# A change to a kernel

A Trainium2 kernel in Tile. Each change is traced through the code before it is run; then its result is given, and at the end why.

## The reference

~~~python
import math
import jax, jax.numpy as jnp
from jax import lax
import numpy as np
D_MODEL = 2048
BATCH = 1
SEQ = 1024
DEPTH = 1
D_MIX = D_MODEL
SB_HEADS = 8
SB_HEAD_DIM = 128
SB_WIDTH = SB_HEADS * SB_HEAD_DIM
DF_HEADS = 8
DF_QK_DIM = 64
DF_V_DIM = 2 * DF_QK_DIM
DF_WIDTH = DF_HEADS * DF_V_DIM
ROPE_DIM = DF_QK_DIM // 4
ROPE_THETA = 500000.0
PLE_DIM = 256
Q_BLOCK = 128
NORM_EPS = 1e-6
SUBLN_EPS = 1e-5
LAMBDA_STD = 0.1
IN_SIZES = (SB_WIDTH, SB_WIDTH, SB_WIDTH, SB_WIDTH,
            DF_HEADS * 2 * DF_QK_DIM, DF_HEADS * 2 * DF_QK_DIM,
            DF_WIDTH, DF_WIDTH)
IN_COLS = sum(IN_SIZES)
kernel_name = "hybrid_stickbreak_diffattn_ple"
def rmsnorm(x, g, eps=NORM_EPS):
    xf = x.astype(jnp.float32)
    y = xf * lax.rsqrt(jnp.mean(xf * xf, axis=-1, keepdims=True) + eps)
    return (y * g.astype(jnp.float32)).astype(x.dtype)
def partial_rope(x, pos):
    half = ROPE_DIM // 2
    inv_freq = ROPE_THETA ** (-jnp.arange(0, ROPE_DIM, 2, dtype=jnp.float32) / ROPE_DIM)
    ang = pos.astype(jnp.float32)[:, None] * inv_freq[None, :]
    cos = jnp.cos(ang)[:, None, None, :].astype(x.dtype)
    sin = jnp.sin(ang)[:, None, None, :].astype(x.dtype)
    x1 = x[..., :half]
    x2 = x[..., half:ROPE_DIM]
    rot = jnp.concatenate([x1 * cos - x2 * sin, x2 * cos + x1 * sin], axis=-1)
    return jnp.concatenate([rot, x[..., ROPE_DIM:]], axis=-1)
def stick_breaking_attention(q, k, v):
    B, S, H, Dh = q.shape
    nb = S // Q_BLOCK
    scale = Dh ** -0.5
    kpos = jnp.arange(S)
    qb = q.reshape(B, nb, Q_BLOCK, H, Dh).transpose(1, 0, 2, 3, 4)
    def block(args):
        qi, bi = args
        z = jnp.einsum('bqhd,bkhd->bhqk', qi, k).astype(jnp.float32) * scale
        qpos = bi * Q_BLOCK + jnp.arange(Q_BLOCK)
        mask = kpos[None, :] < qpos[:, None]
        log_not_beta = jnp.where(mask, -jax.nn.softplus(z), 0.0)
        later = lax.cumsum(log_not_beta, axis=3, reverse=True) - log_not_beta
        w = jnp.where(mask, jnp.exp(jax.nn.log_sigmoid(z) + later), 0.0)
        return jnp.einsum('bhqk,bkhd->bqhd', w.astype(v.dtype), v)
    out = lax.map(block, (qb, jnp.arange(nb)))
    return out.transpose(1, 0, 2, 3, 4).reshape(B, S, H, Dh)
def differential_attention(q, k, v, lam):
    B, S, H, _, dq = q.shape
    nb = S // Q_BLOCK
    scale = dq ** -0.5
    kpos = jnp.arange(S)
    qb = q.reshape(B, nb, Q_BLOCK, H, 2, dq).transpose(1, 0, 2, 3, 4, 5)
    def block(args):
        qi, bi = args
        s = jnp.einsum('bqhcd,bkhcd->bhcqk', qi, k).astype(jnp.float32) * scale
        qpos = bi * Q_BLOCK + jnp.arange(Q_BLOCK)
        mask = kpos[None, :] <= qpos[:, None]
        pr = jax.nn.softmax(jnp.where(mask, s, -jnp.inf), axis=-1)
        a = pr[:, :, 0] - lam * pr[:, :, 1]
        return jnp.einsum('bhqk,bkhd->bqhd', a.astype(v.dtype), v)
    out = lax.map(block, (qb, jnp.arange(nb)))
    return out.transpose(1, 0, 2, 3, 4).reshape(B, S, H, v.shape[-1])
def setup_inputs(seed: int = 0) -> dict:
    key = jax.random.key(seed)
    ks = jax.random.split(key, 16)
    f32 = jnp.float32
    nrm = lambda k, shape, scale: jax.random.normal(k, shape, f32) * scale
    return {
        "x": nrm(ks[0], (BATCH, SEQ, D_MODEL), 1.0),
        "p": nrm(ks[1], (DEPTH, BATCH, SEQ, PLE_DIM), 1.0),
        "norm_mix_g": 1.0 + nrm(ks[2], (DEPTH, D_MODEL), 0.02),
        "w_in": nrm(ks[3], (DEPTH, D_MODEL, IN_COLS), D_MODEL ** -0.5),
        "lambda_q1": nrm(ks[4], (DEPTH, DF_QK_DIM), LAMBDA_STD),
        "lambda_k1": nrm(ks[5], (DEPTH, DF_QK_DIM), LAMBDA_STD),
        "lambda_q2": nrm(ks[6], (DEPTH, DF_QK_DIM), LAMBDA_STD),
        "lambda_k2": nrm(ks[7], (DEPTH, DF_QK_DIM), LAMBDA_STD),
        "subln_g": 1.0 + nrm(ks[8], (DEPTH, DF_V_DIM), 0.02),
        "w_out": nrm(ks[9], (DEPTH, D_MIX, D_MODEL), D_MIX ** -0.5),
        "norm_ple_g": 1.0 + nrm(ks[10], (DEPTH, D_MODEL), 0.02),
        "w_ple_gate": nrm(ks[11], (DEPTH, D_MODEL, D_MODEL), D_MODEL ** -0.5),
        "w_ple_proj": nrm(ks[12], (DEPTH, PLE_DIM, D_MODEL), PLE_DIM ** -0.5),
        "norm_final_g": 1.0 + nrm(ks[13], (D_MODEL,), 0.02),
    }
def reference(x, p, norm_mix_g, w_in, lambda_q1, lambda_k1, lambda_q2, lambda_k2, subln_g,
              w_out, norm_ple_g, w_ple_gate, w_ple_proj, norm_final_g):
    B, S, _ = x.shape
    pos = jnp.arange(S)
    split_at = [int(v) for v in np.cumsum(IN_SIZES)[:-1]]
    h = x
    for i in range(DEPTH):
        lambda_init = 0.8 - 0.6 * math.exp(-0.3 * i)
        hn = rmsnorm(h, norm_mix_g[i])
        proj = hn @ w_in[i]
        sb_q, sb_k, sb_v, sb_g, df_q, df_k, df_v, df_g = jnp.split(proj, split_at, axis=-1)
        sb_shape = (B, S, SB_HEADS, SB_HEAD_DIM)
        sb_out = stick_breaking_attention(sb_q.reshape(sb_shape), sb_k.reshape(sb_shape),
                                          sb_v.reshape(sb_shape)).reshape(B, S, SB_WIDTH)
        qk_shape = (B, S, DF_HEADS, 2, DF_QK_DIM)
        dq = partial_rope(df_q.reshape(qk_shape), pos)
        dk = partial_rope(df_k.reshape(qk_shape), pos)
        lam = (jnp.exp(jnp.sum(lambda_q1[i] * lambda_k1[i]).astype(jnp.float32))
               - jnp.exp(jnp.sum(lambda_q2[i] * lambda_k2[i]).astype(jnp.float32))
               + lambda_init)
        df_out = differential_attention(dq, dk, df_v.reshape(B, S, DF_HEADS, DF_V_DIM), lam)
        df_out = rmsnorm(df_out, subln_g[i], SUBLN_EPS) * (1.0 - lambda_init)
        df_out = df_out.reshape(B, S, DF_WIDTH)
        mixed = jnp.concatenate([sb_out * jax.nn.silu(sb_g), df_out * jax.nn.silu(df_g)], axis=-1)
        h = h + mixed @ w_out[i]
        gate = jax.nn.sigmoid(rmsnorm(h, norm_ple_g[i]) @ w_ple_gate[i])
        h = h + gate * (p[i] @ w_ple_proj[i])
    return rmsnorm(h, norm_final_g)
_drawn_inputs = setup_inputs
def setup_inputs(seed=0):
    import zlib
    import numpy as np
    out = dict(_drawn_inputs(seed))
    spreads = {}
    factors = {'norm_mix_g': 3.93,
     'lambda_k1': 6.312,
     'lambda_q2': 6.707,
     'subln_g': 69.371,
     'norm_ple_g': 200.0,
     'norm_final_g': 21.283,
     'p': 3.172,
     'w_ple_gate': 4.517,
     'w_ple_proj': 3.175}
    for name, (base, spread) in spreads.items():
        noise = np.random.default_rng([zlib.crc32(name.encode()), seed]).standard_normal(out[name].shape)
        drawn = base * np.exp(spread * noise) if base else spread * noise
        out[name] = __import__('jax').numpy.asarray(drawn.astype(out[name].dtype))
    for name, factor in factors.items():
        out[name] = (out[name] * factor).astype(out[name].dtype)
    return out
~~~

## The kernel

This version passes the check below. Parts that the changes do not touch are left out, as marked.

~~~python
import math
from collections import deque
from contextlib import ExitStack
from functools import partial
import numpy as np
import concourse.bass as bass
import concourse.tile as tile
from concourse import mybir
from concourse import bacc as _bacc
from concourse.bass_utils import run_bass_kernel_spmd
F32 = mybir.dt.float32
F32R = mybir.dt.float32r
BF16 = mybir.dt.bfloat16
U16 = mybir.dt.uint16
AF = mybir.ActivationFunctionType
ALU = mybir.AluOpType
AX = mybir.AxisListType
P = 128
D = 2048
S = 1024
HALF = 512
NK = D // P
H = 8
SB_SCALE = 128.0 ** -0.5
DF_SCALE = 64.0 ** -0.5
ORDER = [hd for j in range(8) for hd in (H + j, j)]
NVG = 2 * H
EARLY = ORDER[-2:]
KT = [2 * pc + k2 + 8 * kh for pc in range(4) for k2 in range(2) for kh in range(2)]
EPS = 1e-6
SUB_EPS = 1e-5
PRIO = 300
GVT = 1, 2, 3, 4, 5, 6, 7, 8, 14, 15, 16, 17
# ... lines 34 to 54 stand in the diff
LAM0 = 0.8 - 0.6 * math.exp(0.0)
NEG = -1.0e30
def build(nc, tc, ap):
    with ExitStack() as ctx:
        _body(ctx, nc, tc, ap)
def _body(ctx, nc, tc, ap):
    PSUM = bass.MemoryType.PSUM
    const = ctx.enter_context(tc.tile_pool(name="const", bufs=1))
    xp = ctx.enter_context(tc.tile_pool(name="xp", bufs=1))
    wp = ctx.enter_context(tc.tile_pool(name="wp", bufs=2))
    ev = ctx.enter_context(tc.tile_pool(name="ev", bufs=1))
    pp = ctx.enter_context(tc.tile_pool(name="pp", bufs=2, space=PSUM))
    dram = ctx.enter_context(tc.tile_pool(name="dram", bufs=1, space=bass.MemoryType.DRAM))
    V, G, A, T = nc.vector, nc.gpsimd, nc.scalar, nc.tensor
    gvec = const.tile([P, 3, NK], F32, name="gvec", tag="gvec")
    A.dma_start(gvec, ap["gvec"])
    ident = const.tile([P, P], F32, name="ident", tag="ident")
    masks = const.tile([P, P], BF16, name="masks", tag="masks")
    subg = const.tile([P, 1], F32, name="subg", tag="subg")
    lamv = ev.tile([P, 4, 64], F32, name="lamv", tag="sm", bufs=5)
    onesr = const.tile([P, P], F32R, name="onesr", tag="onesr")
    ones = onesr.bitcast(F32)
    G.memset(ones, 1.0 / P)
    eps6 = const.tile([P, 1], F32, name="eps6", tag="eps6")
    G.memset(eps6, EPS)
    eps5 = const.tile([P, 1], F32, name="eps5", tag="eps5")
    G.memset(eps5, SUB_EPS)
    lsum = const.tile([P, 2], F32, name="lsum", tag="lsum")
    lam = const.tile([P, 1], F32, name="lam", tag="lam")
    LOGS, SIGS = "natural_log_exp_and_others", "sigmoid_and_others"
    wide = []
    qzs = {}
    nqz = [0]
    def consts_late():
# ... lines 89 to 96 left out
        A.activation(out, ms, AF.Ln, bias=eps_t[:, 0:1], scale=scale)
        A.activation(out, out, AF.Exp, scale=-0.5)
# ... lines 99 to 107 left out
        def add(self, t, eng=G):
            if self.first:
                A.activation(self.acc, t, AF.Square)
                self.first = False
            else:
                s = ev.tile([P, HALF], F32, name="sq", tag=self.sq[0], bufs=self.sq[1])
                A.activation(s, t, AF.Square)
                lastadd[0] = eng.tensor_tensor(self.acc, self.acc, s, op=ALU.add)
# ... lines 116 to 129 left out
    def split_scaled(kt, src, gcol, place=None):
# ... lines 131 to 133 left out
        if gcol is None:
            lastx[0] = A.copy(h, src)
# ... lines 136 to 155 left out
    def wprep(wsrc, pc, half, hd, by_halves=False, raw=None, low=None):
# ... lines 157 to 160 left out
        stored = low is not None
        if not stored:
            low = wp.tile([P, 2, 2, 2, P], F32R, name="wlo", tag="wlo")
        lo = low
# ... lines 165 to 168 left out
        def split(o):
            side.later(1, lambda: A.copy(hi[:, o], raw[:, o]))
            if not stored:
                side.later(side.wlo, partial(lows, o))
# ... lines 173 to 177 left out
        return hi, lo if stored else [lo[:, 0], lo[:, 1]], partial(part, slice(1, 2))
    class Stream:
# ... lines 180 to 195 left out
        def prep(self, **kw):
            if self.raws:
                kw["raw"] = self.raws.popleft()
            if self.lows and self.lows[0][0] == len(self.todo):
                kw["low"] = self.lows.popleft()[1]
# ... lines 201 to 213 left out
    class Side:
# ... lines 215 to 219 left out
        def add(self, steps):
            self.q = sorted(self.q + [(self.now + t, fn) for t, fn in steps], key=lambda e: e[0])
# ... lines 222 to 225 left out
        def later(self, dt, fn):
            if self.written:
                self.add([(dt - 1, fn)])
            else:
                fn()
# ... lines 231 to 233 left out
    side = Side()
# ... lines 235 to 265 left out
    def mixed(half, hd, t):
# ... lines 267 to 278 left out
        if half == 1:
            side.later(TICK["neg"], negated)
# ... lines 281 to 288 left out
    def attention(at, pz, half, hd, q, qz, K, KL, VV, sg, vg, rcol):
        sb = hd < H
        seam = ("mid_" if half else "end_") if hd in ORDER[-2:] else ""
        def tk(nm):
            return TICK.get(seam + nm, TICK[nm])
# ... lines 294 to 304 left out
        def scores(c, rb):
            z = pz.tile([P, S], F32, name="z", tag="z")
            rs = slice(rb * P, rb * P + P)
            for ki, k in enumerate(K):
# ... lines 309 to 314 left out
                elif side_by_side:
                    T.matmul(o, q[:, c, rs], k[:, c, 3 * P:], start=True, stop=True)
                elif sb:
# ... lines 318 to 332 left out
            side.later(tk("sb_stick")[0], masked)
            return z
        def weights(rb, c):
# ... lines 336 to 338 left out
            if sb:
# ... lines 340 to 353 left out
                for dt, fn in zip(tk("sb_stick")[1:], (one, two, three)):
                    side.later(dt, fn)
                return
            def top():
                mx = at.tile([P, 1], F32, name="mx", tag="mx", bufs=8)
                add = wide[0][:, 0:nkey - off]
                if rb == 3:
                    V.tensor_tensor(wide[1][:, 0:P], z[:, 2 * P:3 * P], add[:, 0:P], op=ALU.add)
                    add = wide[1][:, 0:nkey - off]
                V.tensor_tensor_reduce(z[:, vw], z[:, vw], add, -DF_SCALE, 3.0e38, ALU.add, ALU.min, mx)
                side.later(tk("df_soft")[1], partial(one, mx))
            def one(mx):
                et = at.tile([P, S], F32, name="et", tag="pt") if c else row_block("et", rb)
                if c == 0:
                    es[rb, 2] = at.tile([P, 2], F32, name="l", tag="l", bufs=8)
                l = es[rb, 2]
                A.activation(et[:, vw], z[:, vw], AF.Exp, bias=mx[:, 0:1], scale=-1.0, accum_out=l[:, c:c + 1])
                es[rb, c] = et, l[:, c:c + 1]
            def inverse():
                l = es[rb, c][1]
                V.reciprocal(es[rb, 2], es[rb, 2])
                V.tensor_tensor(l, l, lam, op=ALU.mult)
            def two():
                et, l = es[rb, c]
                A.activation(et[:, vw], et[:, vw], AF.Copy, scale=l[:, 0:1])
            def three():
                et, l = es[rb, 1]
                e0, r0 = es[rb, 0]
                V.scalar_tensor_tensor(e0[:, vw], e0[:, vw], r0[:, 0:1], et[:, vw], op0=ALU.mult, op1=ALU.subtract)
                ws[rb] = e0
            side.later(tk("df_soft")[0], top)
            if c:
                side.later(tk("df_inv"), inverse)
                side.later(tk("df_soft")[2], two)
                side.later(tk("df_soft")[3], three)
        def values():
            v = at.tile([P, 2, 4, P], F32R, name="v", tag="v")
            whole = ev.tile([P, 4, P], F32, name="vw", tag="xt", bufs=4)
            words = whole.bitcast(U16).rearrange("p a (b c) -> p a b c", c=2)
# ... lines 393 to 404 stand in the diff
            tp = pp.tile([P, 2, 2 * P], F32, name="tp", tag="t")
            for j in range(2):
                for b in range(2):
                    if g0 + j < 2 * pr + b:
                        continue
                    T.transpose(tp[:, j, b * P:(b + 1) * P], ws[2 * pr + b][:, (g0 + j) * P:(g0 + j + 1) * P], ident)
            wh = at.tile([P, 2, 2 * P], F32R, name="awh", tag="awh")
            wl = at.tile([P, 2, 2 * P], F32R, name="awl", tag="awl")
            with tc.high_priority(offset=PRIO if sb else 0):
                parts(pr, g, tp, wh, wl)
        def parts(pr, g, tp, wh, wl):
            lead = None
            o = slice(0, 2)
            if g == 0:
                lead = at.tile([P, 2, P], F32R, name="lead", tag="lead")
                wjs[pr, g] = [lead, (wh[:, 1, :], wl[:, 1, :])]
                o = slice(1, 2)
            else:
                wjs[pr, g] = [(wh[:, j, :], wl[:, j, :]) for j in range(2)]
            def high():
                if g == 0:
                    A.copy(lead[:, 0], tp[:, 0, 0:P])
                A.copy(wh[:, o, :], tp[:, o, :])
            def low():
                if g == 0:
                    V.tensor_tensor(lead[:, 1], tp[:, 0, 0:P], lead[:, 0].bitcast(F32), op=ALU.subtract)
                V.tensor_tensor(wl[:, o, :], tp[:, o, :], wh[:, o, :].bitcast(F32), op=ALU.subtract)
            side.later(tk("parts")[0], high)
            side.later(tk("parts")[1], low)
        def mix(pr, g):
            if g == 0:
                avs[pr] = pp.tile([P, 4, P], F32, name="av", tag="t")
            av4 = avs[pr]
# ... lines 438 to 460 left out
            side.later(tk("sums")[0], lambda: A.copy(sm[:, 1, :], av4[:, 3, :]))
# ... lines 462 to 467 left out
            side.later(tk("sums")[1], summed)
            if sb or pr == 0:
                return
            def squared():
# ... lines 472 to 476 left out
                A.copy(sqh, sq)
                sqs[0] = both, sq, sqh
            def low():
# ... lines 480 to 483 left out
            side.later(tk("squared")[0], squared)
            side.later(tk("squared")[1], low)
        def norm():
# ... lines 487 to 499 left out
            side.later(TICK["norm"][0], roots)
            side.later(TICK["norm"][1], step)
# ... lines 502 to 504 left out
        def tick(k):
            return TICK[seam + k] if seam else TICK[k]
        gap = tick("gap")[half]
        if sb:
            t0 = tick("turn") + 2 * tick("lag") - 64
            ss, t1, tv = [[t0 - tick("lag") + t] for t in tick("sb_scores")], t0 + tick("sb_turn")[half] - 15, tick("sb_v")
        else:
            t0 = tick("turn") - 32
            ss = [[t0 + t for t in tick("df_scores")[2 * rb:2 * rb + 2]] for rb in range(4)]
            t1, tv = t0 + tick("df_turn")[half], t0 + tick("df_v")
        steps = [(t, partial(weights, rb, c)) for rb, ts in enumerate(ss) for c, t in enumerate(ts)]
        steps.append((tv, values))
        for pr, t, n in ((0, t0, n0), (1, t1, n1)):
            for g in range(n):
                if g:
                    steps.append((t + gap * g, partial(mix, pr, g - 1)))
                steps.append((t + gap * g, partial(turn, pr, g)))
            steps.append((t + gap * n, partial(mix, pr, n - 1)))
        if not sb:
            steps.append((t0 - 21.5, partial(A.preload_act_table_set, LOGS)))
            steps.append((t0 + 12, partial(A.preload_act_table_set, SIGS)))
            if half == 0 and hd == ORDER[-2]:
                steps.append((t0 + tick("df_norm") - 2.1, partial(A.preload_act_table_set, LOGS)))
            steps.append((t0 + tick("df_norm"), norm))
        return steps
    with tc.tile_pool(name="at", bufs=2) as at, tc.tile_pool(name="pz", bufs=2, space=PSUM) as pz:
# ... lines 531 to 547 left out
        class Seven:
            def __init__(self, w, n):
# ... lines 550 to 552 left out
                self.made, self.late, self.slot = [], 0, 0
# ... lines 554 to 556 left out
                self.extra, self.pause, self.ticks, self.chore = (), (), False, None
# ... lines 558 to 565 left out
            def split(self, nm, i, hi, lo, gain=None, raw=None, apart=False):
                raw = lo.bitcast(F32) if raw is None else raw
                if gain is None:
                    A.copy(hi, raw)
                else:
                    A.activation(hi, raw, AF.Copy, scale=gain)
                def low():
# ... lines 573 to 577 left out
                if apart:
                    self.soon.append((self.slot + 1, low))
                else:
                    low()
# ... lines 582 to 593 left out
            def load(self, u, parts=((0, slice(0, 4 * P)), (1, slice(0, 4 * P))), between=None):
# ... lines 595 to 605 left out
                def cast(k=slice(0, 2), f=slice(0, 4 * P)):
                    A.copy(hi[:, k, f], raw[:, k, f])
                    V.tensor_tensor(lo[:, k, f], raw[:, k, f], hi[:, k, f].bitcast(F32), op=ALU.subtract)
                return cast, fetch
            def begin(self):
# ... lines 611 to 614 left out
                for n, (ph, u) in enumerate(self.units):
                    for nm, fn in self.sources(n):
                        self.todo.append(((u, ph, nm), nm == "S4", fn, partial(self.wload, n + 2, 22) if nm == "S4" else None))
            def wload(self, n, *bs):
# ... lines 619 to 624 left out
                elif n < len(self.units):
# ... lines 626 to 655 left out
            def whigh(self):
# ... lines 657 to 668 left out
                else:
                    A.copy(t[:, 0], src)
# ... lines 671 to 686 left out
            def flush(self):
# ... lines 688 to 690 left out
                while self.soon:
                    self.slot += 1
                    self.due()
            def due(self):
                fns = [fn for n, fn in self.soon if n <= self.slot]
                self.soon = [e for e in self.soon if e[0] > self.slot]
                for fn in fns:
                    fn()
            def step(self):
                self.slot += 1
                if self.slot not in self.pause:
                    self.whigh()
                    self.wlow()
                if self.slot in self.extra:
# ... lines 705 to 707 left out
                if self.chore:
                    self.chore(self.slot)
                for _ in range(3 if len(self.xq) > 8 and not self.calm else 2):
                    e = next((e for e in self.xq if e[0] <= self.slot), None)
# ... lines 712 to 781 left out
        todo = deque([partial(split1, 1, i) for i in range(4)])
        todo.insert(2, partial(cast0, *parts[2]))
        todo.append(partial(cast1, *parts[2]))
        for i in range(4):
            todo.extend(combine(i))
            todo.extend(partial(divide, nm, i) for nm in (("S2", "S1", "S4") if i < 2 else ("S2", "S1")))
        todo.extend(partial(divide, "S3", i) for i in range(4))
# ... lines 789 to 793 left out
        for u in range(0, NVG, 2):
            aa = [pp.tile([P, HALF], F32, name="pa", tag="acc", bufs=2) for _ in range(2)]
            for i in range(2):
# ... lines 797 to 800 left out
                A.copy(s1, aa[i])
# ... lines 802 to 818 left out
            for i in range(2):
                gv.product(u + i, 0, "A12", aa[i], False)
                o = ftile()
                A.copy(o, aa[i])
# ... lines 823 to 867 left out
        def load_x(nm, i):
# ... lines 869 to 871 left out
            if src:
# ... lines 873 to 875 left out
                return partial(gv.split, nm, i, hi, lo, gcol(src[1]), raw, True)
            nc.sync.dma_start(lo.bitcast(F32), xcomb_d[("S1", "S2", "S3", "S4").index(nm), i])
            return partial(gv.split, nm, i, hi, lo, gcol(ka) if nm == "S3" else None, None, True)
# ... lines 879 to 887 left out
                    V.tensor_tensor(ssa[hf], ssa[hf], t, op=ALU.add)
            return fn
        X1 = {}
        def load_x1(i):
            kt = KT[8 + i]
            hi = xp.tile([P, HALF], F32R, name=f"xh{kt}", tag=f"xh{kt}")
            lo = xp.tile([P, HALF], F32R, name=f"xl{kt}", tag=f"xl{kt}")
            nc.sync.dma_start(lo.bitcast(F32), h_d[1, kt])
            def fn():
                A.activation(hi, lo.bitcast(F32), AF.Copy, scale=gcol(kt))
                gv.lastx = V.scalar_tensor_tensor(lo, lo.bitcast(F32), gcol(kt), hi.bitcast(F32), op0=ALU.mult, op1=ALU.subtract)
                X1[kt] = hi, lo
            return fn
        def after(u, ph, nm):
            if u < NVG - 1:
                return
            if ph == 0:
                gv.xq.extend((gv.slot + 2, load_x(nm, i)) for i in range(4))
            elif nm in ("S2", "S4"):
                gv.xq.extend((gv.slot + 2, load_x1(i + (4 if nm == "S4" else 0))) for i in range(4))
        gv.after = after
        gv.free = {12: stream.ahead, 21: stream.ahead}
        gv.extra, gv.pause = TICK["gvx"]
        chores = deque()
        for u in range(8):
            chores.extend((ap["w_out"][u, 0, k][:, 0], wout_d[u, k, 0], wout_d[u, k, 1]) for k in range(2))
        for hd in EARLY:
            for pc in range(4):
                chores.extend((ap["w_in"][hd][pc][:, o].rearrange("p a b c -> p (a b c)"), None, wlo_d[hd, pc][:, o].rearrange("p a b c -> p (a b c)")) for o in range(2))
        work, done = [], []
        rows = deque((kt, hf) for kt in range(NK) for hf in (1, 0))
        fetched = deque()
        def chore(slot):
# ... lines 921 to 941 stand in the diff
                V.tensor_tensor(lo, raw, hi.bitcast(F32), op=ALU.subtract)
                done.append(((hi, lo), hi_d, lo_d))
        gv.chore = chore
        prod = gv.prod
        def rest_of(st_, first):
            u, ph, b, c, s1, u2 = st_
            nm, o_, t, hf, blk = ("A22", b, s1, 0, 0) if first else ("S4", c, u2, 1, 1)
            prod(u, ph, nm, o_, False)
            o = ftile()
            V.tensor_tensor(o, o_, t, op=ALU.add)
            if ph and first:
                V.tensor_tensor(o, o, parts_of[u][hf], op=ALU.add)
                finished(o, hf, u)
            else:
                vput(o, ph, hf, blk, u)
        rstds, halves, totals = {}, {}, {}
        def split_sum(hf):
            high, low = halves[hf] = [ev.tile([P, HALF], F32R, name=nm, tag="xt", bufs=4) for nm in ("ssah", "ssal")]
            A.copy(high, ssa[hf])
            V.tensor_tensor(low, ssa[hf], high.bitcast(F32), op=ALU.subtract)
        def total(hf):
            ps = totals[hf] = pp.tile([P, HALF], F32, name="ssps", tag="acc", bufs=2)
            high, low = halves[hf]
            T.matmul(ps, onesr, high, start=True, stop=False)
            T.matmul(ps, onesr, low, start=False, stop=True)
        steps = {}
        def root(hf):
            A.activation(ssa[hf], totals[hf], AF.Ln, bias=eps6[:, 0:1], scale=1.0 / NK)
            A.activation(ssa[hf], ssa[hf], AF.Exp, scale=-0.5)
            rstds[hf] = ssa[hf]
        def refined(hf, i):
            if i == 0:
                steps[hf] = ev.tile([P, HALF], F32, name="nt", tag="xt", bufs=4)
            t, ps, r = steps[hf], totals[hf], ssa[hf]
            if i == 0:
                V.scalar_tensor_tensor(t, ps, EPS * NK, r, op0=ALU.add, op1=ALU.mult)
            elif i == 1:
# ... lines 979 to 989 stand in the diff
                t = at.tile([P, 2, HALF], F32, name="part", tag="qz")
                parts_of[u] = [t[:, i, :] for i in range(2)]
            else:
                parts_of[u] = [ev.tile([P, HALF], F32, name="part", tag="xt", bufs=4) for _ in range(2)]
            for hf in (1, 0):
                nc.sync.dma_start(parts_of[u][hf], vg_d[hf, 0, u])
        def finished(o, hf, u):
            V.tensor_tensor(o, o, ssa[hf], op=ALU.mult)
            planes = parts_of[u][hf].bitcast(U16)
            words = o.bitcast(U16).rearrange("p (a b) -> p a b", b=2)
            def divided():
                for c in range(2):
                    A.copy(planes[:, c * HALF:(c + 1) * HALF], words[:, :, c])
                G.dma_start(vt_d[hf, u], planes)
            gv.soon.append((gv.slot + 1, divided))
        late = deque(partial(divide, "S4", i) for i in (2, 3))
        prev = None
        for ph in range(2):
            for u in range(NVG):
                last = ph == 1 and u == NVG - 1
                early = ph == 0 and u in s1s
                s1 = s1s.pop(u) if early else ev.tile([P, HALF], F32, name="s1", tag="sq", bufs=2)
                if ph:
                    a = pp.tile([P, HALF], F32, name="pa", tag="acc", bufs=2)
                    prod(u, ph, "A11", a, True)
                    A.copy(s1, a)
                    rest_of(prev, True)
                    load_parts(u)
                elif not early:
                    nc.sync.dma_start(s1, vgpart_d[u])
                if ph == 0 and u % 3 == 0 and u < NVG - 1:
                    b, c = [pp.tile([P, HALF], F32, name="pb", tag="acc", bufs=2) for _ in range(2)]
                else:
# ... lines 1023 to 1035 left out
                    prod(u, ph, "S3", b, False)
                    u3 = at.tile([P, HALF], F32, name="u3", tag="sg", bufs=3)
                    V.tensor_tensor(u3, b, s1, op=ALU.add)
                    return u3
                if ph:
                    rest_of(prev, False)
                    p2()
                    if last:
                        u3 = p3()
                        c = pz.tile([P, 2, HALF], F32, name="pc", tag="z")[:, 0, :]
                    prod(u, ph, "S1", c, True)
                else:
                    if prev:
                        rest_of(prev, True)
                    prod(u, ph, "S1", c, True)
                    if prev:
                        rest_of(prev, False)
                if not last:
                    u3 = p3()
                o = ftile()
                V.tensor_tensor(o, c, u3, op=ALU.add)
                vput(o, ph, 0, 1, u)
                prev = u, ph, b, c, s1, u2
                if ph and u < 8:
                    A.dma_start(h_d[1, KT[8 + u]], xsrc(1, KT[8 + u]))
                if ph == 0 and u < 4:
                    one, two = visit(u)
                    gv.xq.extend([(gv.slot + 3, one), (gv.slot + 5, two)])
                if ph == 0 and u in (4, 5, 6):
                    gv.xq.extend((gv.slot + 3, load_x(nm, i)) for i in ((0,), (1,), (2, 3))[u - 4] for nm in ("A11", "A12"))
        rest_of(prev, True)
        stream.prep()
        rest_of(prev, False)
        for i in range(4):
            X1[KT[i]], X1[KT[4 + i]] = gv.XC["A11", i], gv.XC["A12", i]
        side.written = True
        side.add([(t, gv.xq.popleft()[1]) for t in GVT[-len(gv.xq):]])
        rcols = {}
        def rcol_of(hf):
            ps = pp.tile([P, 4], F32, name="rcps", tag="t")
            for j in range(4):
                T.matmul(ps[:, j:j + 1], rstds[hf][:, j * P:j * P + P], ones[:, 0:1], start=True, stop=True)
            def fn():
                for i, c in enumerate((-SB_SCALE, SB_SCALE)):
                    V.tensor_scalar(rcols[hf][:, i, :], ps, c, None, op0=ALU.mult)
            side.later(1, fn)
        def rope_of(hf):
            cs = at.tile([P, 2, HALF], F32, name="cs", tag="cs", bufs=1)
            G.dma_start(cs, ap["rope"][:, :, hf * HALF:hf * HALF + HALF])
            return cs
        def scale_rope(hf, cs):
            (V if hf else G).tensor_tensor(cs, cs, rstds[hf].unsqueeze(1).to_broadcast([P, 2, HALF]), op=ALU.mult)
        for hf in range(2):
            rcols[hf] = const.tile([P, 2, 4], F32, name=f"rcol{hf}", tag=f"rcol{hf}")
        wide.append(ev.tile([P, S], BF16, name="wide", tag="sq", bufs=2))
        G.memset(wide[0][:, P:], 0.0)
        G.dma_start(wide[0][:, 0:P], ap["masks"][:, 1, :])
        wide.append(at.tile([P, 5 * P], F32, name="wide3", tag="st"))
        G.memset(wide[1], 0.0)
        X0 = {}
        def load_x0(kt):
            hi = xp.tile([P, HALF], F32R, name=f"xh{kt}", tag=f"xh{kt}")
            lo = xp.tile([P, HALF], F32R, name=f"xl{kt}", tag=f"xl{kt}")
            nc.sync.dma_start(lo.bitcast(F32), h_d[0, kt])
            def split():
                A.activation(hi, lo.bitcast(F32), AF.Copy, scale=gcol(kt))
                V.scalar_tensor_tensor(lo, lo.bitcast(F32), gcol(kt), hi.bitcast(F32), op0=ALU.mult, op1=ALU.subtract)
                X0[kt] = hi, lo
            return split
        op = Seven(lambda u, ph, k: ap["w_out"][u, ph, k], 8)
        op.lasta = [None, None]
        tw_d = dram.tile([8, 2, P, 2, HALF], F32, name="tw_d", tag="tw_d")
        hcomb_d = dram.tile([4, 8, P, HALF], F32, name="hcomb_d", tag="hcomb_d")
# ... lines 1109 to 1111 left out
        def load_operand(ph, nm, i, eng=nc.sync):
# ... lines 1113 to 1122 left out
            return partial(op.split, nm, i, hi, lo, apart=ph > 0)
# ... lines 1124 to 1131 left out
        def gate_operand(nm, i, eng):
# ... lines 1133 to 1144 left out
            return partial(op.split, "g" + nm, i, hi, lo, gain, apart=True)
        def gate_loads(nm, i0, n=4, eng=nc.sync):
            e = [(op.slot + (3 if nm in ("A11", "A12") else GLAT.get(nm, 2)), gate_operand(nm, i0 + j, eng)) for j in range(n)]
# ... lines 1148 to 1157 left out
        def row_squares(hf, o):
# ... lines 1159 to 1169 left out
            def add():
                V.tensor_tensor(t, t, t0, op=ALU.add)
                add_squares(2 * hf, t)
            op.soon.append((op.slot + 1, add))
# ... lines 1174 to 1177 left out
        def put(o, ph, hf, ch):
            if ph:
                G.dma_start(h_d[hf, ch], o)
                op.soon.append((op.slot + 2, partial(row_squares, hf, o)))
            else:
                G.dma_start(h_d[hf, ch], o, accum_op=ALU.add)
        def after(u, ph, nm):
            if u == 7 and ph == 0:
                op.xq.extend((op.slot + 2, load_operand(1, nm, i)) for i in range(4))
            elif u == 7:
# ... lines 1188 to 1190 left out
        op.after = after
        op.extra = TICK["opx"]
        prod, product, wload, xq = op.prod, op.product, op.wload, op.xq
        def operands(nm, *at_):
            for i, (t0, t1) in enumerate(at_):
                def load(i=i, lag=t1 - t0):
                    side.add([(lag, load_operand(0, nm, i))])
# ... lines 1198 to 1204 left out
        def last_steps():
            for nm in ("A11", "A12", "S2", "S4", "S1", "S3", "A22"):
                operands(nm, *TICK[nm])
            raw, high, low, st, cs_ = (wp, "wraw"), (wp, "whi"), (wp, "wlo"), (at, "st"), (at, "cs")
            ring = raw, raw, cs_, high, low, high, low, raw, raw, cs_, high, low, high, low, st, st
            first_of = [(u + i, k) for u in range(0, 8, 2) for k in range(2) for i in range(2)]
            for (u, k), t0, place in zip(first_of, TICK["wf"], ring):
                weights_first(u, k, t0, *place)
            side.add(zip(TICK["begun"], (begun, op.whigh, led, led, led)))
# ... lines 1214 to 1221 left out
        side.add([(24, partial(scale_rope, 1, cs)), (27, partial(rcol_of, 1)), (29, partial(rcol_of, 0))])
        qzt = at.tile([P, 2, HALF], F32R, name="qz", tag="qz")
        G.memset(qzt.bitcast(F32), 0.0)
        for half in (1, 0):
            X = X0 if half == 0 else X1
            for hd in ORDER:
# ... lines 1228 to 1238 left out
                if half == 1 and hd == ORDER[-1]:
                    def swap(pc):
                        for i, kt in enumerate((pc * 2, pc * 2 + 8, pc * 2 + 1, pc * 2 + 9)):
                            side.add([(TICK["x0"][pc][i], load_x0(kt))])
                    side.add([(8 * pc + TICK["x0_at"][pc], partial(swap, pc)) for pc in range(4)])
# ... lines 1244 to 1256 left out
                if sb:
                    def taken(c, acc=acc, qk=qk, rstd=rstd, store_k=store_k):
                        if c == 0:
                            t = at.tile([P, 2, HALF], F32R, name="q", tag="q")
                            f = f32t("qk")
                            A.copy(f, acc[c])
                        else:
                            t = at.tile([P, 2, HALF + P], F32R, name="k", tag="k")
                            f = f32t("qk")
                            if seam == "mid_":
                                A.copy(f, acc[c])
# ... lines 1268 to 1271 left out
                        def low():
# ... lines 1273 to 1275 left out
                        side.later(TICK["sb_split"][0], lambda: A.copy(t[:, 0, :HALF], f))
                        side.later(TICK["sb_split"][1], low)
                    if half == 0 and hd == ORDER[-1]:
                        last_steps()
                else:
                    def taken(c, acc=acc, qk=qk, store_k=store_k, cs=cs):
# ... lines 1282 to 1288 left out
                        A.copy(f, acc[c])
                        qk[c] = t
                        rows = [(slice(64 * b, 64 * b + 64), slice(64 - 64 * b, 128 - 64 * b)) for b in range(2)]
                        def high():
                            for b, (r, ro) in enumerate(rows):
                                A.copy(t[r, b, :HALF], f[r])
                                if c == 0:
                                    A.copy(other[r, b, :], f[r])
                                else:
                                    A.copy(t[ro, b, :HALF], f[r])
                        def low(b):
                            r, ro = rows[b]
# ... lines 1301 to 1306 left out
                        def ends():
                            for b, (r, ro) in enumerate(rows):
                                for rr in (r, ro):
                                    A.copy(t[rr, b, HALF:], other[r, 0, 3 * P:].bitcast(F32))
                        steps = [lambda: V.stream_shuffle(sw, f, SWAP),
# ... lines 1312 to 1314 left out
                                 high, partial(low, 0), partial(low, 1)] + [ends] * c
                        side.add(zip(TICK[seam + "qk"[c] + "_turn"], steps))
                side.add([(t, partial(taken, c)) for c, t in enumerate(TICK[seam + "taken"])])
# ... lines 1318 to 1321 left out
                if half == 0:
# ... lines 1323 to 1329 left out
                    side.add([(TICK["kv"], load_kv)])
                    K.append(k2)
                    VV.append(v2)
                side.add([(t, fn) for t, fn in zip(TICK["sb_vg" if sb else "df_vg"],
                                                   (load_vg, partial(normed, 1), gate, gated))])
                side.add(attention(at, pz, half, hd, q, qz, K, KL, VV, sg, vg, rcols[half]))
                if half == 1 and hd == ORDER[-2]:
                    cs = rope_of(0)
                    side.add([(TICK["cs"], partial(scale_rope, 0, cs))])
# ... lines 1339 to 1344 left out
        for u in range(0, 8, 2):
            for nm in ("A11", "A12"):
                if nm == "A11":
                    aa = []
                for i in range(2):
# ... lines 1350 to 1354 left out
                    A.copy(o, aa[i])
# ... lines 1356 to 1404 left out
        def second_diffs(u, ks):
# ... lines 1406 to 1418 left out
            op.soon.append((op.slot + 1, store))
            return t2
        gate_weights = []
        for u in range(8):
            for nm in ("A11", "A12"):
                for ks in range(2):
                    gate_weights.append(((u, "g" + nm, ks), False, lambda u=u, nm=nm, ks=ks: raws[u, nm][ks],
                                         partial(first_load, u + 1, nm, ks)))
        for u in range(8):
            for nm in ("S2", "S1", "S4"):
                for ks in range(2):
                    fn = {"S2": partial(second_diffs, u, ks), "S1": lambda u=u, ks=ks: raws[u % 2, ks, 11], "S4": lambda u=u, ks=ks: raws[u % 2, ks, 22]}[nm]
                    gate_weights.append(((u, "g" + nm, ks), nm == "S4", fn, partial(second_hook, u, ks) if nm == "S4" else None))
        for u in range(8):
            for nm in ("S3", "A22"):
                for ks in range(2):
                    gate_weights.append(((u, "g" + nm, ks), False, lambda u=u, nm=nm, ks=ks: raws[u, nm][ks],
                                         partial(last_load, u + 1, nm) if ks else None))
# ... lines 1437 to 1457 left out
        def rest_of(st_, first):
# ... lines 1459 to 1464 left out
            if (ph, hf, ch) == (1, 1, 15):
                hi, lo = op.places(GPLACE["A12"][7], "gA12")
                op.soon.append((op.slot + 1, partial(op.split, "gA12", 7, hi, lo, gvec[:, 1, 15:16], o, True)))
            if ph == 1:
                hrows[u, hf] = o
                if not first:
                    lag = {6: 10, 7: 7}.get(u, 1)
                    op.soon.extend((op.slot + lag + i, fn) for i, fn in enumerate(sums(u, hq, hrows.pop((u, 0)), hrows.pop((u, 1)))))
# ... lines 1473 to 1479 left out
        def embedding(half):
            ph, pl = [at.tile([P, 2, HALF], F32R, name=nm, tag="qz") for nm in ("ph", "pl")]
            emb[half] = ph, pl
            for k in range(2):
                praw = praws.pop(0)
                A.copy(ph[:, k, :], praw)
# ... lines 1486 to 1492 left out
        def plew(u, c, tag="awh"):
            if u < 8:
                wr = pws.pop((u, c))
                w = at.tile([P, 2, 2, P], F32R, name="pwhl", tag=tag)
                A.copy(w[:, 0], wr)
# ... lines 1498 to 1506 left out
        for ph in range(2):
            for u in range(8):
# ... lines 1509 to 1515 left out
                if ph:
                    a = pp.tile([P, HALF], F32, name="pa", tag="acc", bufs=2)
                    prod(u, ph, "A11", a, True)
                    A.copy(s1, a)
                    if prev:
                        rest_of(prev, True)
                elif not early:
# ... lines 1523 to 1561 left out
                if last:
                    hi, lo = op.places(GPLACE["A11"][7], "gA11")
                    op.soon.append((op.slot + 1, partial(op.split, "gA11", 7, hi, lo, gvec[:, 1, 7:8], hq[:, 0, :], True)))
# ... lines 1565 to 1572 left out
                if ph == 0 and 1 <= u < 5:
                    for nm, i in (("A11", u - 1), ("A12", u - 1)):
                        xq.append((op.slot + 3, load_operand(1, nm, i, A)))
# ... lines 1576 to 1592 left out
        def norm(tiles):
            out, high, low = tiles
            ps = pp.tile([P, HALF], F32, name="ssps", tag="t")
            T.matmul(ps, onesr, high, start=True, stop=False)
            T.matmul(ps, onesr, low, start=False, stop=True)
# ... lines 1598 to 1606 left out
            op.soon.extend([(op.slot + 1, roots), (op.slot + 2, step)])
        def load_sums(half, tags):
# ... lines 1609 to 1612 left out
            def split():
                total, high = r
                V.tensor_tensor(total, total, high.bitcast(F32), op=ALU.add)
                r.append(at.tile([P, HALF], F32R, name="suml", tag="sg", bufs=3))
                A.copy(high, total)
                V.tensor_tensor(r[2], total, high.bitcast(F32), op=ALU.subtract)
            op.soon.append((op.slot + TICK["sumlag"], split))
# ... lines 1620 to 1625 left out
        def gating1(u, c, o, z):
# ... lines 1627 to 1634 left out
            op.soon.extend([(op.slot + 1, lambda: A.activation(o, o, AF.Sigmoid)), (op.slot + 2, gate), (op.slot + 3, squared)])
        pa = {}
        def p1(u):
# ... lines 1638 to 1643 left out
            A.copy(s1, pa[u])
# ... lines 1645 to 1786 left out
        def final1(ch, u_):
# ... lines 1788 to 1793 left out
            if u_ < 5:
                op.soon.append((op.slot + 3, fn))
# ... lines 1796 to 1798 left out
        def gating0(u, c, o, z):
# ... lines 1800 to 1804 left out
            def squared():
                if u == 0 and c == 1:
                    A.activation(s2, t, AF.Square)
                else:
                    A.activation(o, t, AF.Square)
                    op.soon.append((op.slot + 1, lambda: V.tensor_tensor(s2, s2, o, op=ALU.add)))
                A.activation(t, t, AF.Copy, scale=gvec[:, 2, u + 8 * c:u + 8 * c + 1])
            op.soon.extend([(op.slot + 1, lambda: A.activation(o, o, AF.Sigmoid)), (op.slot + 2, gate), (op.slot + 3, squared)])
# ... lines 1813 to 1830 left out
        for u in range(6):
# ... lines 1832 to 1846 left out
            elif u == 1:
# ... lines 1848 to 1920 left out
        def root():
            rstd_from(ms[0], 1.0 / NK, eps6, EPS, r0, rt[:, TQ[0]])
# ... lines 1923 to 1980 left out
        root()
# ... lines 1982 to 2087 left out
~~~

## The check

Each version is built for the chip and then run in the instruction-level simulator with its race detector on. The run must end, and the outputs must be finite and agree with the reference within bounds. A version can fail by a data race, a semaphore race, a deadlock, NaN or inf, wrong values, a read of memory that it has not written, or a refusal by the build. The simulator fills memory that was never written with NaN and refuses most reads of bytes that still belong to an earlier tile. Tile gives a tile its slot at its first write; tiles of one tag take their slots in the order in which the code first writes them, while other ready work may be reordered; a deadlock over slots is found when the kernel is built.

## Change 1, to the kernel above

~~~diff
--- before.py
+++ after.py
@@ -34,21 +34,21 @@
 GLAT = {'S4': 4, 'S1': 4, 'S2': 4, 'S3': 3}
 TICK = {
     "neg": 2, "cs": 27, "x0_at": (7, 7, 8, 7), "end_df_soft": (1, 1.5, 4.5, 5.5), "df_inv": 4, "mid_df_inv": 2.7,
-    "end_df_inv": 4.5, "sumlag": 2, "gvx": ((22, 27), (80, 85)), "chore": (85, 0, 0), "rows": 19, "opx": (8, 12), "turn": 76, "lag":
+    "end_df_inv": 4.5, "sumlag": 2, "gvx": ((22, 27), (80, 85)), "chore": 86, "rows": 25, "opx": (8, 12), "turn": 76, "lag":
     15, "gap": (4, 6), "parts": (1, 2), "vparts": (2, 3), "sums": (0, 2), "squared": (3, 4.5), "norm": (1, 4), "df_scores":
-    (-20, -16, -13, -8, -4, 0, 4, 8), "df_turn": (19, 19), "df_v": -6, "df_norm": 44.5, "sb_scores": (-2, 5.5, 13.5, 22),
+    (-20, -16, -13, -8, -4, 0, 4, 8), "df_turn": (19, 19), "df_v": -15.5, "df_norm": 44.5, "sb_scores": (-2, 5.5, 13.5, 22),
     "sb_turn": (32, 36), "sb_v": 19, "df_soft": (1, 1.5, 4, 5.5), "sb_stick": (1, 1, 3, 5.5), "taken": (28, 31), "sb_split":
-    (1, 2), "kv": 9, "df_vg": (25, 42, 58, 59.5), "sb_vg": (4, 16, 24, 25.5), "q_turn": (-1.0, 5.5, 5, 6.5, 10, 12,
+    (1, 2), "kv": 9, "df_vg": (20, 42, 58, 59.5), "sb_vg": (4, 16, 24, 25.5), "q_turn": (-1.0, 5.5, 5, 6.5, 10, 12,
     13.5), "k_turn": (-4.5, 8, 8.5, 10, 13.5, 15, 16, 17.5), "x0": ((3, 5, 13, 12), (6, 7, 14, 15), (5, 6, 14, 16), (5, 5,
     13, 11)), "A11": ((11.5, 12.5), (9.6, 16), (9.5, 21), (10.1, 23.5)), "A12": ((18.6, 33), (17.7, 31), (18.0, 35), (18.6,
     37)), "S2": ((28.5, 42), (25.6, 43), (33.0, 62), (29.6, 62)), "S4": ((35.5, 64), (38.5, 70), (44.5, 78), (45.5, 78.5)),
     "S1": ((56.5, 70), (58.5, 70), (58.0, 76), (75.5, 85)), "S3": ((76, 88), (89.5, 97), (89.6, 99), (86.5, 95)), "A22":
     ((88, 101), (91, 107), (72, 107), (103, 110)), "wf": (18, 21.5, 22, 25, 25.5, 33, 33.5, 38, 42, 46, 50, 54, 58, 62, 66,
     70), "begun": (86.5, 91.5, 93.5, 94.5, 93.5), "mid_turn": 76, "mid_lag": 17, "mid_gap": (4, 7), "mid_df_scores": (-20,
-    -16, -9, -8.5, -1, -0.5, 4, 8), "mid_df_turn": (19, 17), "mid_df_v": -6, "mid_df_norm": 44.5, "mid_sb_scores": (-3, 5,
+    -16, -9, -8.5, -1, -0.5, 4, 8), "mid_df_turn": (19, 17), "mid_vparts": (1, 2), "mid_df_v": 0.5, "mid_df_norm": 44.5, "mid_sb_scores": (-3, 5,
     12.5, 21), "mid_sb_turn": (32, 36), "mid_sb_v": 18, "mid_taken": (28, 31), "mid_q_turn": (-1.5, 4.5, 4.5, 5.5, 9.5,
     11.5, 12.5), "mid_k_turn": (-1.5, 8, 8.5, 9, 13.5, 15, 16, 17.5), "end_turn": 76, "end_lag": 15, "end_gap": (4, 6),
-    "end_df_scores": (-23, -16, -15, -8, -4, 0, 4, 8), "end_df_turn": (18.5, 19), "end_df_v": -6, "end_df_norm": 44.5,
+    "end_df_scores": (-23, -16, -15, -8, -4, 0, 4, 8), "end_df_turn": (18.5, 19), "end_df_v": -15.5, "end_df_norm": 44.5,
     "end_sb_scores": (-2, 6, 13.5, 22), "end_sb_turn": (32, 36), "end_sb_v": 19, "end_taken": (28, 31), "end_q_turn": (-1.0,
     5, 5, 6.5, 10, 12, 13.5), "end_k_turn": (-4.5, 8, 8.5, 10, 13.5, 15, 16, 17.5),
 }
@@ -393,12 +393,12 @@
             planes = vg[0].bitcast(U16).rearrange("p (c a b) -> p c a b", c=2, a=4)
             for c in range(2):
                 A.copy(words[:, :, :, c], planes[:, c])
-            side.later(TICK["vparts"][0], lambda: A.copy(v[:, 0], whole))
+            side.later(tk("vparts")[0], lambda: A.copy(v[:, 0], whole))
             def low():
                 V.tensor_tensor(v[:, 1], whole, v[:, 0].bitcast(F32), op=ALU.subtract)
                 if half == 1:
                     G.dma_start(v_d[hd], v.rearrange("p a b c -> p (a b c)"))
-            side.later(TICK["vparts"][1], low)
+            side.later(tk("vparts")[1], low)
             VV.insert(0, v)
         def turn(pr, g):
             g0 = 2 * (pr + g)
@@ -921,21 +921,22 @@
             q = slot - TICK["rows"]
             if q >= 0 and fetched and fetched[0][0] <= slot:
                 fetched.popleft()[1]()
-            if q >= 0 and rows and (q * 11) % 16 < 11:
+            if q >= 0 and rows and q % 5 < 4:
                 fetched.append((slot + 3, square(*rows.popleft())))
             if slot in joint:
                 joint.pop(slot)()
-            if slot % 3 == 0 and done:
+            at_ = (slot - TICK["chore"]) % 7 if slot >= TICK["chore"] else None
+            if at_ in (1, 4) and done:
                 (hi, lo), hi_d, lo_d = done.pop()
                 if hi_d is not None:
                     nc.sync.dma_start(hi_d.bitcast(F32), hi.bitcast(F32))
                 nc.sync.dma_start(lo_d.bitcast(F32), lo.bitcast(F32))
-            if slot % 3 == 0 and chores and slot >= TICK["chore"][0] and not TICK["chore"][1] <= slot < TICK["chore"][2]:
+            if at_ in (1, 4) and chores:
                 src, hi_d, lo_d = chores.popleft()
                 raw = ev.tile([P, HALF], F32, name="craw", tag="xt", bufs=4)
                 nc.sync.dma_start(raw, src)
                 work.append((raw, hi_d, lo_d))
-            elif slot % 3 == 2 and work:
+            elif at_ in (0, 3) and work:
                 raw, hi_d, lo_d = work.pop()
                 hi, lo = [ev.tile([P, HALF], F32R, name=nm, tag="xt", bufs=4) for nm in ("chi", "clo")]
                 A.copy(hi, raw)
@@ -979,11 +980,11 @@
                 V.scalar_tensor_tensor(t, t, -0.5 / NK, r, op0=ALU.mult, op1=ALU.mult)
             else:
                 V.scalar_tensor_tensor(r, t, 1.5, r, op0=ALU.add, op1=ALU.mult)
-        joint = {67: partial(split_sum, 1), 68: partial(split_sum, 0), 70: lambda: (total(1), total(0)), 71: partial(root, 1), 73: partial(root, 0)}
-        joint.update({72 + i: partial(refined, 1, i) for i in (0, 2)})
-        joint[73] = lambda: (refined(1, 1), root(0))
-        joint.update({75 + i: partial(refined, 0, i) for i in range(3)})
-        joint[79] = consts_late
+        joint = {71: partial(split_sum, 1), 72: partial(split_sum, 0), 74: lambda: (total(1), total(0)), 75: partial(root, 1)}
+        joint.update({76 + i: partial(refined, 1, i) for i in (0, 2)})
+        joint[77] = lambda: (refined(1, 1), root(0))
+        joint.update({79 + i: partial(refined, 0, i) for i in range(3)})
+        joint[88] = consts_late
         parts_of = {}
         def load_parts(u):
             if u:
~~~

### Trace

1. Hunks in the diff's order.
 - TICK: `chore` goes from a triple to 86, `rows` from 19 to 25, `df_v` and `end_df_v` from -6 to -15.5, `mid_df_v` to 0.5, `df_vg[0]` from 25 to 20; `mid_vparts` (1, 2) is new.
 - `values`: `TICK["vparts"]` becomes `tk("vparts")`. Tags `v` and `xt`.
 - `chore`: row cadence `q % 5 < 4`. Staging moves from thirds of a slot count to `at_` in a period of seven. Tag `xt`, DRAM `wout_d` and `wlo_d`.
 - `joint`: split, total, root and refine move four slots later, and `consts_late` goes to 88. `ssa`, PSUM tag `acc`, tags `xt`.

2. Does `values` still run after the load of `vg`? For a df head, `t0 = 76 - 32 = 44`, so `values` is at 44 - 15.5 = 28.5, and `load_vg` is at 20. At the end seam the sum is the same. At mid it is 44.5. All follow 20, so `vg[0]` is bound and its DMA is traced. Tile orders the DMA before `A.copy(words[...], planes[:, c])`.

3. Does `v` exist before the first `mix`? At mid, `VV.insert(0, v)` is called at 44.5. `mid_vparts` gives the high copy at about 44.5 and the low at about 45.5, as `later` adds `dt - 1`. The first turn is at 44, and the first mix at 44 + `mid_gap[1]` = 51 if `half` is 1. The mid seam only exists for half 1, so 51 is the figure. Both planes are written first. With the old parts (2, 3) the low would be at about 46.5, also in time.

4. `tk("vparts")` must resolve for every seam. `TICK.get(seam + nm, TICK[nm])` yields `mid_vparts` for mid, and falls back to `vparts` for "end_" and for the empty string. No KeyError. The sb head at mid takes `values` at 18, parts at 19 and 20, still in high-then-low order.

5. Could an earlier `v` overtake the slot of a live one? The tag has two buffers in `at`. Steps of `8 * pc` over four `pc` suggest 32 ticks a head. The df `v` is then first written near 30, the following sb one near 32 + 20 = 52, and the next df one near 64 + 29.5 = 93.5. The first df head's last mix, with `t1 = 63` and one gap of 6, lies near 69. So the readers are traced before the slot is wanted again, and Tile's release wait is satisfiable. The tag of `v2` is left out.

6. Are all rows squared before `split_sum`? `rows` has 16 × 2 = 32 entries. From slot 25, `q % 5 < 4` takes four per five slots: q = 0..3, 5..8, up to 35..38. The last is taken at slot 63 and becomes ready at 66. One fetched entry is served per slot, and arrivals are slower than that, so there is no backlog. Slot 66 precedes 71 and 72. Closed. The old cadence ended at q = 46, slot 65, ready at 68, exactly with `split_sum(0)` at 68. That only works if the counter was no higher than 18 when `gv.chore = chore` was set.

7. The `joint` dictionary: 71 split(1), 72 split(0), 74 totals, 75 root(1), 76 refined(1,0), 77 refined(1,1) with root(0), 78 refined(1,2), 79 to 81 refined(0, 0..2). No key is overwritten; the old explicit `73` entry was overwritten by the pair, now written once at 77. Each refine reads `steps[hf]` made at `i == 0`. Two `acc` tiles are taken at 74 and the last read of them is at 79, rather than at 70 and 75, and their slots are free only as release waits allow. The readers `root` and `refined` do not depend on later `acc` tiles. That order closes the deadlock question for the printed part.

8. `ssa` is final at slot 81. Its consumer `finished` runs in phase 1, in `p2` and, in `rest_of`, under `if ph and first` with a `prev` from phase 1, so at u = 0 of phase 1 at the earliest. Phase 0 has five `prod` calls a unit in this loop (S2, S3, S1, and A22, S4 in `rest_of`), so 16 × 5 = 80 slots, less the two postponed. The first consumer is near slot 83. Closed.

9. Does the staging finish? `chores` holds 8 × 2 = 16 `w_out` pieces and 2 × 4 × 2 = 16 `w_in` pieces, 32 in all, the `w_in` ones last. Each goes load, split, store. Loads occur at `at_` 1 and 4, splits at 0 and 3, stores at 1 and 4. First trips: load 87, split 89, store and load 90, split 93, store and load 94. A middle trip, k = 8: loads at 143 and 146. For k = 15: loads at 86 + 105 + 1 = 192 and 195, splits at 194 and 198, stores at 195 and 199.

10. So slot 199 must be reached. `chore` is called in `step`; `flush` increments the slot but calls only `due`. The code after the loop runs `rest_of(prev, True)`, `stream.prep()`, `rest_of(prev, False)`, then moves `gv.xq` to `side`. No line there drains `chores`, `work` or `done`.

11. How many slots are there? The first loop uses `gv.product`, not `prod`, and step 6 shows that its 32 products cannot have counted: a counter at 32 would have broken the old row sums. Phase 0 then gives 80 and phase 1 seven products a unit: 16 × 7 = 112. The periods five and seven in the new code agree. The total is about 192. The bodies of `prod` and `begin` are left out, so a small offset cannot be excluded. The old schedule loaded from 87 in threes: last load 87 + 93 = 180, split 182, store 183. That fits 192.

12. At 192 slots, the thirty-first load occurs at 192 and is never split, and the thirty-second never occurs. Those are `EARLY[1]`, `pc = 3`, both `o`, so `wlo_d[EARLY[1], 3]` has no writer. The name `lows` in `Stream.prep` says that stored low parts are handed to `wprep`, where `stored = low is not None` skips the computation of the low parts. The load lines are left out, but nothing else printed writes `wlo_d`. The read would then return bytes never written.

13. `consts_late` at 88: the readers of its results (`subg`, `lam`) belong to attention, after the loop. Slot 88 is well inside the count. Closed.

14. Weighing: the tick moves and the row and `joint` shifts close. The staging tail needs slot 199 against a count of about 192. On that count the forecast is a failure at the first read of the unwritten DRAM low plane. The hidden offset of the slot counter is the main doubt; about seven extra slots would make it pass.

Verdict before the run: it reads memory that it has not written, or goes out of bounds (chance of passing: 46 in 100).

### Result

The version produced NaN or inf.

~~~text
NonfiniteError: wlo_d_86 has 131072 nan elements, 100%
~~~

## Trying a fix

Step 12 already names the fault. `wlo_d_86` fits `wlo_d[EARLY[1], 3]`: its 131072 elements are 128 × 1024, both `o` pieces, hence 100%. Steps 9 to 11 give the schedule. A repair must finish staging whatever the slot count; a drain does so and keeps the seven-slot cadence.

~~~diff
--- before.py
+++ after.py
@@ -1070,4 +1070,8 @@
         for i in range(4):
             X1[KT[i]], X1[KT[4 + i]] = gv.XC["A11", i], gv.XC["A12", i]
+        tail_slot = gv.slot
+        while chores or work or done:
+            tail_slot += 1
+            chore(tail_slot)
         side.written = True
         side.add([(t, gv.xq.popleft()[1]) for t in GVT[-len(gv.xq):]])
~~~

The drain runs `chore` until all three queues are empty, so the last pieces are split and stored before the attention steps are traced. `rows` and `joint` should be empty by then. At most a few `xt` tiles are added, each released by its own split or store. The risks are a left-out holder of `xt`, or an earlier left-out read of `wlo_d`; both look small beside a hidden second fault in the moved ticks. Chance of passing: 85 in 100.

The patched version passed the check.

The run confirms that finishing the queues after the loop cures the fault; the patched version was not run on a chip. It does not fix the slot count, since the drain fits any count. What it gives up is spacing: the leftover loads, splits and stores are traced with no products between them. The moved ticks passed only together, so no hunk is proven alone. A repair need not hold for every slot count, as the try says: an earlier `TICK["chore"]` or a shorter period would also bring the last store forward, but neither was run. The message does not say which of the eight entries of `wlo_d` staged by `chore` it names; that it is `wlo_d[EARLY[1], 3]` is inferred from the order of `chores`.

## Why change 1 failed

Each piece of a staged buffer has to be stored before that piece is read. The rule comes from the code: among the printed lines only the store in `chore` writes this buffer, and after the last slot no printed line called `chore`. Before the change the thirds protected it, with the last load at 180 and its store at 183. A chip would most likely be harmed too, since `stored` makes `wprep` use whatever bytes lie there as low parts (not run).

The trace in hindsight. The forecast was right. Steps 9, 10 and 12 decided it and hold, with the count of about 192 slots in step 11 against a last store at 199; the run fits that count but does not give it. That both halves were missing fits a last slot before 195, where the first of them would have been stored. The patched version's drain works for any count, so its pass does not narrow this further. Step 11 rested on the left-out bodies of `prod` and `begin`. Step 12 inferred the reader from `low is not None`, as the load is left out. Step 5 guessed the head spacing and the number of turns.

To carry over. When work issued from a slot counter is slowed or started later, compute the slot of its last store and compare it with the number of slots the loop provides, and check whether anything drains the queue afterwards.
